# A change to a kernel

A Trainium2 kernel in raw Bass. Each change is traced through the code before it is run; then its result is given, and at the end why.

## The inputs

From the reference program:

~~~python
D_MODEL = 1024
BATCH = 1
SEQ = 256
DEPTH = 2
GRID_W = 64
CTX_LEN = 256
HEAD_DIM = 64
ATTN_WIDTH = D_MODEL // 2
N_Q_HEADS = ATTN_WIDTH // HEAD_DIM
N_KV_HEADS = 2
Q_GROUP = N_Q_HEADS // N_KV_HEADS
KV_WIDTH = N_KV_HEADS * HEAD_DIM
ATTN_SCALE = HEAD_DIM ** -0.5
Q_BLOCK = 128
ROPE_THETA = 10000.0
POOL_WINDOWS = (2, 4, 8, 16)
POOL_WIDTH = D_MODEL - ATTN_WIDTH
POOL_GROUP_DIM = POOL_WIDTH // len(POOL_WINDOWS)
IN_A_WIDTH = ATTN_WIDTH + 2 * KV_WIDTH + POOL_WIDTH
OUT_A_WIDTH = ATTN_WIDTH + POOL_WIDTH
CHUNK = 128
GMLP_WIDTH = D_MODEL
GMLP_GROUPS = 8
GMLP_GROUP_DIM = GMLP_WIDTH // GMLP_GROUPS
D_FF = 2816
N_MOD = 9
EPS = 1e-6
N_EVEN = (DEPTH + 1) // 2
N_ODD = DEPTH // 2
CHUNK_2 = 64
ROPE_BASE = 10000.0
RET_HEADS = 4
RET_DIM = 128
RET_VDIM = 128
ATT_HEADS = 8
ATT_DIM = 64
ATT_LEFT_CHUNKS = 8
REL_CLIP = 128
REL_SIZE = CHUNK_2 - 1 + REL_CLIP + 1
SB_HEADS = 16
SB_DIM = 64
SB_BLOCK = 128
N_EXPERTS = 16
N_GROUPS = 4
TOP_K = 2
D_EXPERT = 512
def setup_inputs(seed=0):
    out = dict(first_inputs(seed))
    for name, value in second_inputs(seed + 1).items():
        if name != "x":
            out[name + "_2"] = value
    return out
def setup_inputs(seed=0):
    import zlib
    import numpy as np
    out = dict(_drawn_inputs(seed))
    spreads = {}
    factors = {'qk_norm_g': 5.309,
     'norm1_g_2': 4.371,
     'att_q_norm_g_2': 5.34,
     'att_k_norm_g_2': 7.848,
     'att_rel_bias_2': 3.883}
    for name, (base, spread) in spreads.items():
        noise = np.random.default_rng([zlib.crc32(name.encode()), seed]).standard_normal(out[name].shape)
        drawn = base * np.exp(spread * noise) if base else spread * noise
        out[name] = __import__('jax').numpy.asarray(drawn.astype(out[name].dtype))
    for name, factor in factors.items():
        out[name] = (out[name] * factor).astype(out[name].dtype)
    return out
~~~

## The kernel

This version passes the check below. Parts that the changes do not touch are left out, as marked.

~~~python
from contextlib import ExitStack
import numpy as np
import concourse.bass as bass
from concourse import mybir
ALU = mybir.AluOpType
ACT = mybir.ActivationFunctionType
AX = mybir.AxisListType
F32 = mybir.dt.float32
F32R = mybir.dt.float32r
P = 128
D = 1024
KT = D // P
S = 256
# ... lines 14 to 18 left out
EPS = 1e-6
WINDOWS = (2, 4, 8, 16)
CH = 64
NE, NG, DE = 16, 4, 512
ET = DE // P
REL = 192
BIG = 1e30
# ... lines 26 to 31 stand in the diff
MOD_TILES = 30 * KT
N_FIRST, N_DUAL = 2, 3
ROW_TILE0 = (N_FIRST + N_DUAL) * KT
N_ROWS = 25
DOWN_ROWS = {0: (15, KT), 1: (15 + KT, 2)}
N_ROWS_C = 13
UNITS = (
    ("mod", N_FIRST * 4), ("up0", FT), ("down0", KT), ("a_in", 5), ("a_out", 4),
    ("up1", FT), ("down1", KT), ("up2", FT), ("down2", KT), ("c_in", 8), ("c_out", 4),
    ("up3", FT), ("down3", KT), ("e_in", 14), ("e_out", 4), ("moe0", NE * 6),
    ("o_in", 12), ("o_out", 4), ("moe1", NE * 6),
)
UNIT0 = {}
_u = 0
for _name, _n in UNITS:
    UNIT0[_name] = _u
# ... lines 48 to 56 left out
LIN0 = {"a_in": 0, "a_out": 5, "c_in": 9, "c_out": 17, "e_in": 21, "e_out": 35, "o_in": 39, "o_out": 51}
# ... lines 58 to 94 left out
FFNS = ((0, 0, 2), (2, 0, 8), (3, 72, 2), (5, 72, 8))
# ... lines 96 to 142 left out
    before = np.concatenate([strict, np.ones((P, P)), strict], 1)
    t["before"], t["after"] = before, (before - 1.0) * BIG
    return np.concatenate([np.asarray(t[k], np.float32).reshape(P, n) for k, n in _TABS], 1)
class Line:
    def __init__(self, eng, sem):
        self.eng, self.sem, self.n = eng, sem, 0
    def __call__(self, instruction):
        instruction.then_inc(self.sem, 1)
        self.n += 1
    def wait(self):
        self.eng.wait_ge(self.sem, self.n)
def repeat(eng, n, step, body, peel=0, tail=0):
# ... lines 155 to 167 left out
def wait(eng, sem, value):
    if not isinstance(value, int) or value > 0:
        eng.wait_ge(sem, value)
def row(ap, i):
    return ap[:, bass.ds(i, 1), :].rearrange("p a n -> p (a n)")
def program(nc, x_in, cols_in, tabs_in, pool_w_in, w_sp_in, b_sp_in, router_in, router_b_in, rel_in,
            mod_w, mod_dual, mod_rows, up_w, down_w, lin_w, moe_w, ext_dram, out):
    with ExitStack() as ctx:
        def sb(name, shape):
            return ctx.enter_context(nc.sbuf_tensor(name, shape, F32))
        def sem(name):
            return ctx.enter_context(nc.semaphore(name))
        def rounded(name, at, shape):
            return nc.alloc_sbuf_tensor_at(name, shape, F32R, offset=at)
# ... lines 182 to 187 stand in the diff
        h_parts = rounded("h_parts", H_at, [P, KT, 2 * S])
        H_LOW, H_HIGH = h_parts[:, :, 0:S], h_parts[:, :, S:2 * S]
        G_at = -(-nc.sbuf_base // 32) * 32
        G = sb("G", [P, FT, 2 * S])
        SG_at = -(-nc.sbuf_base // 32) * 32
        SG = sb("SG", [P, 4, BANK])
        CAT_at = -(-nc.sbuf_base // 32) * 32
# ... lines 195 to 213 left out
        rt, rs = roots[:, 0, :], roots[:, 1, :]
        cond_rows = sb("cond_rows", [P, N_ROWS, KT])
        over = ctx.enter_context(nc.sbuf_tensor("over", [1, 1], mybir.dt.int32))
        small = sb("small", [P, 64])
        eps = sb("eps", [P, 1])
        work = sb("work", [P, 24, 32])
# ... lines 220 to 225 stand in the diff
        act_line, dve_line = sem("act_line"), sem("dve_line")
        cond_ready, mods_ready = sem("cond_ready"), sem("mods_ready")
        rows_full = [sem(f"rows_full{k}") for k in range(4)]
        acc_steps, colsum_done, rows_taken = sem("acc_steps"), sem("colsum_done"), sem("rows_taken")
        sq_ready, ms_psum, rt_ready, xn_ready, h_ready = (
            sem(n) for n in ("sq_ready", "ms_psum", "rt_ready", "xn_ready", "h_ready"))
        silu_ready, g_ready, x_updated = sem("silu_ready"), sem("g_ready"), sem("x_updated")
        lin_ready = sem("lin_ready")
        hsq_ready, hms_psum, hrt_ready, hn_ready = (
            sem(n) for n in ("hsq_ready", "hms_psum", "hrt_ready", "hn_ready"))
        rot_psum, rot_ready = sem("rot_psum"), sem("rot_ready")
        pool_psum, pool_ready, poolw_psum = sem("pool_psum"), sem("pool_ready"), sem("poolw_psum")
        at_scores, at_max, at_exp, at_probs, at_tpsum, at_tready, at_out, at_kept = (
            sem(n) for n in ("at_scores", "at_max", "at_exp", "at_probs", "at_tpsum", "at_tready",
                             "at_out", "at_kept"))
        cat_ready = sem("cat_ready")
        v_sums, v_ready, sv_psum = sem("v_sums"), sem("v_ready"), sem("sv_psum")
        re_scores, re_decayed, re_out, re_kept = (
            sem(n) for n in ("re_scores", "re_decayed", "re_out", "re_kept"))
        sb_scores, sb_z, sb_zs, sb_log, sb_l, sb_lm, sb_sums, sb_w, sb_a, sb_out, sb_kept = (
            sem(n) for n in ("sb_scores", "sb_z", "sb_zs", "sb_log", "sb_l", "sb_lm", "sb_sums", "sb_w",
                             "sb_a", "sb_out", "sb_kept"))
        ro_psum, ro_scores, ro_masks, ro_ranks, ro_listed = (
            sem(n) for n in ("ro_psum", "ro_scores", "ro_masks", "ro_ranks", "ro_listed"))
        ht_psum, ht_ready, ht_low = sem("ht_psum"), sem("ht_ready"), sem("ht_low")
        w_high, w_low = sem("w_high"), sem("w_low")
        mo_sel, mo_gpsum, mo_ghigh, mo_gathered, mo_tpsum, mo_tready, mo_silu, mo_g = (
            sem(n) for n in ("mo_sel", "mo_gpsum", "mo_ghigh", "mo_gathered", "mo_tpsum", "mo_tready",
                             "mo_silu", "mo_g"))
        mo_gtpsum, mo_gthigh, mo_gtready, mo_yhigh, mo_y = (
            sem(n) for n in ("mo_gtpsum", "mo_gthigh", "mo_gtready", "mo_yhigh", "mo_y"))
        y_psum = sem("y_psum")
        rest = [{n: sem(f"rest{l}_{n}") for n in ("full0", "full1", "full2", "full3", "unit", "tpsum", "t",
                                                  "bpsum", "b", "silu", "weighted", "g")} for l in range(2)]
        dual_full = [sem(f"dual_full{k}") for k in range(2)]
        hr_ready, hb_psum = sem("hr_ready"), sem("hb_psum")
        dual_steps, dual_summed, scales_ready = sem("dual_steps"), sem("dual_summed"), sem("scales_ready")
        h_high, h_low = sem("h_high"), sem("h_low")
        stored, eps_ready = sem("stored"), sem("eps_ready")
        def tab(name):
            return tabs[:, TAB[name]]
        def col(name):
            return cols[:, COL[name]]
# ... lines 269 to 274 stand in the diff
        g_parts = rounded("g_parts", G_at, [P, FT, 2 * S])
        UP_HIGH = [g_parts[:, KT * i:KT * (i + 1), S:2 * S] for i in range(2)]
        IN_HIGH = [rounded(f"IN_HIGH{i}", G_at + (7168 + UW * i) * 4, [P, UW])[:, :] for i in range(2)]
        def by_tile(ap):
            return ap.rearrange("p (k c) -> p k c", k=KT)
        def scratch(at, *shape):
# ... lines 281 to 302 left out
        WIDE = GROUP * CAP
        HTH = rounded("HTH", CAT_at, [P, TT, D])
        HTL = (rounded("HTL0", CB_at + KT * WIDE * 4, [P, D]), rounded("HTL1", late_at + KT * WIDE * 4, [P, D]))
# ... lines 306 to 310 left out
        GXH, GXL = (rounded(name, G_at + (at + i * ET * CAP) * 4, [P, ET * CAP]) for i, name in enumerate(("GXH", "GXL")))
# ... lines 312 to 314 left out
        GATE, GT = sg_flat[:, 0:DE], sg_flat[:, DE:2 * DE]
# ... lines 316 to 319 left out
        def w_high_tiles(i):
            return (W_FLAT[i % 3][:, :].rearrange("p (k c) -> p k c", k=KT) if i % 3 < 2 else H_HIGH)
# ... lines 322 to 329 left out
            if not before.startswith("down"):
                return G[:, d, 0:N]
            return CAT[:, d, :] if N == S else SG[:, d, :] if d < 4 else cat_flat[:, (d - 4) * N:(d - 3) * N]
        def mean_squares(n):
            return PS[:, 0 if NORMS[n][5].startswith("moe") else 7, 0:NORMS[n][0]]
        block = ctx.enter_context(nc.Block())
# ... lines 336 to 341 stand in the diff
                return w[bass.ds(i, 1)].rearrange("a p n -> p (a n)")
            def stream(name, n, w, first, width=UW, peel=0):
                u0 = UNIT0[name]
                repeat(sp, n, SLOTS, lambda g, s, i: load(u0 + s, g, 1, i + (u0 + 1), width,
                                                          source(w, i + first)), peel)
            def up(f):
                lead, first = 2, UNIT0[f"up{f}"]
                for i in range(lead):
                    load(first + i, 0, 0, first + i + 1, UW, source(up_w, FT * f + i))
                for n, j0, rows, row0, dual in ups(f):
                    def body(g, s, i):
                        if not (isinstance(i, int) and j0 + i + lead >= FT):
                            load(first + lead + j0 + s, g, 0, i + (first + lead + j0 + 1), UW,
                                 source(up_w, i + (FT * f + j0 + lead)))
                        for k in dual_chunks(dual, s):
                            q = g * KT + k
                            wait(sp, dual_steps, q * 2 - 2)
                            sp.dma_start(DUAL_W[:, k % 2, :], source(mod_dual, q)).then_inc(dual_full[k % 2], 16)
                        for r, k in chunks(rows, s):
                            q = g * (KT * rows) + (KT * (row0 + r) + k)
                            wait(sp, acc_steps, q - 3)
                            sp.dma_start(ROWS_W[:, k % 4, :], source(mod_rows, q)).then_inc(rows_full[k % 4], 16)
                    repeat(sp, n, 4, body, peel=1 if f == 0 else 0)
            def down(f):
                u0, lead = UNIT0[f"down{f}"], 2
                r0, n_rows = DOWN_ROWS.get(f, (0, 0))
                if not n_rows:
                    stream(f"down{f}", KT, down_w, KT * f, FT * P)
                    return
                for i in range(lead):
                    load(u0 + i, 0, 0, u0 + i + 1, FT * P, source(down_w, KT * f + i))
                for i in range(KT):
                    if i + lead < KT:
                        load(u0 + i + lead, 0, 0, u0 + i + lead + 1, FT * P, source(down_w, KT * f + i + lead))
                    for k in range(KT if i < n_rows else 0):
# ... lines 377 to 382 stand in the diff
                sp.wait_ge(ro_listed, l + 1)
                with sp.If(sp.value_load(over[0:1, 0:1], min_val=0, max_val=1) > 0):
                    sp.wait_ge(unit_done, u0 + NE * 6)
                    def body(g, s, i):
                        wait(sp, sems["unit"], i - 3)
                        sp.dma_start(ring[:, s, 0:UW], source(moe_w, i + NE * 6 * l)).then_inc(sems[f"full{s}"], 16)
                    repeat(sp, NE * 6, SLOTS, body, peel=1)
                    sp.wait_ge(sems["unit"], NE * 6)
            stream("mod", N_FIRST * 4, mod_w, 0, peel=1)
            up(0)
            down(0)
            stream("a_in", 5, lin_w, LIN0["a_in"])
            stream("a_out", 4, lin_w, LIN0["a_out"])
            up(1)
            down(1)
            up(2)
            down(2)
            stream("c_in", 8, lin_w, LIN0["c_in"])
            stream("c_out", 4, lin_w, LIN0["c_out"])
            up(3)
# ... lines 403 to 413 stand in the diff
            sp.wait_ge(stored, 16)
        @block.tensor
# ... lines 416 to 422 stand in the diff
                    for k in range(KT):
                        last = mm(PS[:, 6, 2 * (ct + c):2 * (ct + c) + 2], w[:, k, c * P:(c + 1) * P],
                                  cond[:, k, 0:2], start=(k == 0), stop=(k == KT - 1))
                last.then_inc(unit_done, 1)
            def first_mods():
                u0 = UNIT0["mod"]
                pe.wait_ge(cond_ready, 1)
                for i in range(N_FIRST * 4):
# ... lines 431 to 433 left out
                    arrived(u0 + i)
                    mod_unit(u0 + i, 2 * i)
# ... lines 436 to 453 left out
            def norm(n):
                N = NORMS[n][0]
# ... lines 456 to 459 left out
            def up(f):
                N = NORMS[FFNS[f][0]][0]
# ... lines 462 to 464 left out
                for n, j0, rows, row0, dual in ups(f):
                    def body(g, s, i):
# ... lines 467 to 469 left out
                        else:
                            pe.wait_ge(w_low, i + (SPLIT0[f"up{f}"] + j0 + 1))
                        wait(pe, g_ready, i + (FT * f + j0 - depth + 1))
                        w = slot(u)
                        for h in range(2):
                            dst = PS[:, 2 * (s % 2) + h, :] if N > S else PS[:, s % 4, h * S:(h + 1) * S]
                            for k in range(KT):
                                if isinstance(i, int) and i + j0 == 0 and h == 0:
                                    (h_arrived if N > S else h_split)(FFNS[f][0], k)
                                if N == S:
                                    high = UP_HIGH[s % 2][:, k, h * P:(h + 1) * P]
                                    low = by_tile(ring_low[:, u % SLOTS, 0:UW])[:, k, h * P:(h + 1) * P]
# ... lines 482 to 486 left out
                        last.then_inc(unit_done, 1)
# ... lines 488 to 495 left out
            def down(f):
                N = NORMS[FFNS[f][0]][0]
                sides, u0 = N // S, UNIT0[f"down{f}"]
# ... lines 499 to 501 left out
                def body(g, s, i):
# ... lines 503 to 507 left out
                    last.then_inc(unit_done, 1)
# ... lines 509 to 511 left out
            def in_products(name, i, s, dst, weights_move, at, first):
                slot_i = (UNIT0[name] + i) % SLOTS
                if name in SPLIT0:
                    high, low = by_tile(IN_HIGH[s % 2]), by_tile(ring_low[:, slot_i, 0:UW])
# ... lines 516 to 525 left out
            def in_arrived(name, unit, g, s, i):
                if name in SPLIT0:
                    pe.wait_ge(w_low, i + (SPLIT0[name] + unit + 1))
# ... lines 529 to 551 left out
            def out_proj(name):
                u0 = UNIT0[name]
# ... lines 554 to 623 left out
            def mixer_a():
                u0 = UNIT0["a_in"]
# ... lines 626 to 694 left out
            def mixer_o():
                by_features("o_in", 8, 0, 0, 8)
                by_tokens("o_in", 4, 8, 8)
                pe.wait_ge(lin_ready, LIN_TILE0["o_in"] + 12)
# ... lines 699 to 730 left out
            def moe(l):
                u0, v0, e0 = UNIT0[f"moe{l}"], SPLIT0[f"moe{l}"], NE * l
# ... lines 733 to 754 left out
                def gather(g, d, bank):
                    for t in range(TT):
                        low = HTL[t][:, d * P:(d + 1) * P]
                        for i, h in enumerate((HTH[:, t, d * P:(d + 1) * P], low)):
                            last = mm(PS[:, bank, 0:WIDE], h, LIST[g % 2][:, t, :], start=(t + i == 0), stop=(t + i == TT))
                    last.then_inc(mo_gpsum, 1)
                def turn_list(e):
                    words = LIST_WORDS[e // GROUP % 2][:, :, e % GROUP * CAP:(e % GROUP + 1) * CAP]
                    for t in range(TT):
                        tr(PS[0:CAP, 3, t * P:(t + 1) * P], words[:, t, :], tab("ident"))
                    for t in range(TT):
                        last = mm(PS[0:CAP, 3, S:S + 1], words[:, t, :], work[:, 22, t * NE + e:t * NE + e + 1],
                                  start=(t == 0), stop=(t == TT - 1))
                    last.then_inc(mo_tpsum, 1)
                def scatter(e):
                    pe.wait_ge(mo_y, 2 * (e0 + e) + 2)
                    pe.wait_ge(mo_tready, e0 + e + 1)
                    for d in range(KT):
                        for i, y in enumerate((YGH, YGL)):
                            mm(PS[:, 4 + d // 2, (d % 2) * S:(d % 2 + 1) * S], y[0:CAP, d * P:(d + 1) * P],
                               LIST_T[0:CAP, e % 2, :], start=(e == 0 and d % 2 == 0 and i == 0),
                               stop=(e == NE - 1 and d % 2 == 1 and i == 1), skip_group_check=True)
                pe.wait_ge(mo_sel, 4 * l + 1)
                for d in range(KT):
                    if d >= 3:
# ... lines 780 to 835 stand in the diff
                                for i, (x, w) in enumerate(((GXH, high), (GXH, low), (GXL, high))):
                                    last = mm(PS[0:CAP, n, :].rearrange("p (a c) -> p a c", a=2), x[:, part_g],
# ... lines 838 to 843 stand in the diff
            def rest_pass(l):
                sems = rest[l]
                with pe.If(pe.value_load(over[0:1, 0:1], min_val=0, max_val=1) > 0):
                    comb = work[:, 17, :].rearrange("p (t e) -> p t e", t=TT)
                    for t in range(TT):
                        last = tr(PS[0:NE, 1, t * P:(t + 1) * P], comb[:, t, :], tab("ident"))
# ... lines 850 to 860 left out
                    def body(g, s, e):
                        for f in range(ET):
                            u = 6 * s + f
                            pe.wait_ge(sems[f"full{u % SLOTS}"], g * 48 + 16 * (u // SLOTS + 1))
# ... lines 865 to 870 left out
                            last.then_inc(sems["unit"], 1)
                        for h in range(2):
                            u = 6 * s + 4 + h
                            pe.wait_ge(sems[f"full{u % SLOTS}"], g * 48 + 16 * (u // SLOTS + 1))
# ... lines 875 to 881 left out
                            last.then_inc(sems["unit"], 1)
# ... lines 883 to 911 left out
        def _(act):
            line = Line(act, act_line)
            af = act.activation
# ... lines 915 to 917 left out
            def norm(n):
                N, base, shift, _, _, before = NORMS[n]
                load_table(SQRT)
                for d in range(KT):
                    wait(act, x_updated, UPDATES[before] - (KT - 1 - d) * (N // S) if n else 0)
                    af(squares(n, d), X[:, d, 0:N], ACT.Square).then_inc(sq_ready, 1)
# ... lines 924 to 926 left out
                af(rt[:, 0:N], mean_squares(n), ACT.Sqrt, bias=eps[:, 0:1]).then_inc(rt_ready, 1)
                if n == 0:
                    act.wait_ge(scales_ready, 2)
                def high(d):
                    act.wait_ge(h_ready, H_TILE0[n] + d + 1)
                    af(H_HIGH[:, d, :], H[:, d, 0:S], ACT.Copy).then_inc(h_high, 1)
                for d in range(KT):
                    act.wait_ge(xn_ready, KT * n + d + 1)
                    for j in range(N // S):
                        h = H[:, d, j * S:(j + 1) * S]
                        af(h, h, ACT.Identity, scale=NA[:, n, j, d:d + 1],
                           bias=mod_col(base, shift, d, j)).then_inc(h_ready, 1)
                    if n in H_SPLIT0 and d:
                        high(d - 1)
                if n in H_SPLIT0:
# ... lines 942 to 948 stand in the diff
                u = UNIT0[f"up{f}"] + s
                act.wait_ge(full[u % SLOTS], g * 16 + 16 * (u // SLOTS + 1))
                act.wait_ge(unit_done, i + (UNIT0[f"up{f}"] - 1))
                af(UP_HIGH[s % 2], by_tile(ring[:, u % SLOTS, 0:UW]), ACT.Copy).then_inc(w_high, 1)
            def up(f):
                N = NORMS[FFNS[f][0]][0]
                for n, j0, _, _, _ in ups(f):
                    def body(g, s, i):
                        if f and not (isinstance(i, int) and i + j0 + 1 >= FT):
                            split(f, g, s + j0 + 1, i + (j0 + 1))
                        act.wait_ge(unit_done, i + (UNIT0[f"up{f}"] + j0 + 1))
                        wait(act, g_ready, i + (FT * f + j0 - 3))
                        src = PS[:, 2 * (s % 2), :] if N > S else PS[:, s % 4, 0:S]
                        af(SG[:, s % 4, 0:N], src, ACT.Silu).then_inc(silu_ready, 1)
                    repeat(act, n, 4, body, peel=(1 if f == 0 else 0))
            def evacuate(name, tile, unit, dst, func=ACT.Copy):
                if name in SPLIT0 and unit + 1 < dict(UNITS)[name]:
                    split_in(name, unit + 1)
                act.wait_ge(unit_done, UNIT0[name] + unit + 1)
# ... lines 968 to 970 left out
                af(dst, src, func).then_inc(lin_ready, 1)
            def head_norm(which, src, sq):
                number, n, bank, _ = HEAD_NORMS[which]
                load_table(SQRT)
                for c in range(n):
                    w = slice(c * BANK, (c + 1) * BANK)
                    af(sq[:, w], src[:, w], ACT.Square).then_inc(hsq_ready, 1)
                act.wait_ge(hms_psum, number)
                af(work[:, 0, 0:8 * n], PS[:, bank, 0:8 * n], ACT.Sqrt, bias=eps[:, 0:1]).then_inc(hrt_ready, 1)
            def attention(which):
# ... lines 981 to 983 left out
                for s in range(19):
# ... lines 985 to 992 left out
                    if 2 <= s <= 17:
# ... lines 994 to 997 left out
                        af(PT[:, it % 2, 0:W], PS[:, 4 + it % 2, 0:W], ACT.Copy).then_inc(at_tready, 1)
                    if s >= 3 and (s - 3) % 4 == 3:
                        i = (s - 3) // 4
                        act.wait_ge(at_out, first + 4 * i + 4)
                        af(CAT[:, cat0 + i, :], PS[:, 6 + i % 2, 0:S], ACT.Copy).then_inc(at_kept, 1)
            def mixer_a():
# ... lines 1004 to 1011 left out
                for c in range(2):
                    af(A_POOLED[:, 2 * c:2 * c + 2, :], PS[:, 4 + c, :].rearrange("p (g n) -> p g n", g=2),
                       ACT.Copy).then_inc(pool_ready, 1)
                act.wait_ge(cat_ready, 1)
                attention("a")
            def mixer_c():
# ... lines 1018 to 1025 left out
                af(small[:, 18:20], small[:, 16:18], ACT.Sqrt, scale=1.0 / D, bias=eps[:, 0:1]).then_inc(v_sums, 1)
            def mixer_e():
# ... lines 1028 to 1037 left out
                for c in range(2):
                    act.wait_ge(re_out, 2 * c + 2)
                    af(E_T[:, c * BANK:(c + 1) * BANK], PS[:, 4 + c, :], ACT.Copy).then_inc(re_kept, 1)
# ... lines 1041 to 1044 left out
            def mixer_o():
# ... lines 1046 to 1050 left out
                for s in range(19):
                    if s < 16:
# ... lines 1053 to 1060 left out
                        af(e, e, ACT.Ln, bias=1.0).then_inc(sb_log, 1)
                    if 2 <= s <= 17:
# ... lines 1063 to 1065 left out
                        af(a, a, ACT.Exp).then_inc(sb_a, 1)
                    if s >= 3 and s % 2 == 0:
                        tile = (s - 3) // 2
                        act.wait_ge(sb_out, 2 * tile + 2)
                        af(CAT[:, tile, :], PS[:, 4 + tile % 2, 0:S], ACT.Copy).then_inc(sb_kept, 1)
            def moe(l):
                u0, e0 = UNIT0[f"moe{l}"], NE * l
                act.wait_ge(ro_psum, l + 1)
                af(work[:, 0, :], PS[:, 0, 0:TT * NE], ACT.Sigmoid).then_inc(ro_scores, 1)
                for c in range(4):
# ... lines 1076 to 1086 stand in the diff
                def listed(e):
                    act.wait_ge(mo_tpsum, e0 + e + 1)
                    af(LIST_T[0:CAP, e % 2, :], PS[0:CAP, 3, 0:S], ACT.Copy)
# ... lines 1090 to 1127 stand in the diff
                sems = rest[l]
                with act.If(act.value_load(over[0:1, 0:1], min_val=0, max_val=1) > 0):
                    act.wait_ge(sems["tpsum"], 1)
                    af(combT, PS[0:NE, 1, 0:S], ACT.Copy).then_inc(sems["t"], 1)
                    for c in range(8):
                        act.wait_ge(sems["bpsum"], c + 1)
                        af(CB[:, 2 * c:2 * c + 2, :], PS[:, c % 4, :].rearrange("p (e n) -> p e n", e=2), ACT.Copy)\
                            .then_inc(sems["b"], 1)
                    def body(g, s, e):
                        for f in range(ET):
                            act.wait_ge(sems["unit"], e * 6 + (f + 1))
                            wait(act, sems["weighted"], e * 4 + (f - 3))
                            af(SG[:, f, 0:S], PS[:, f, 0:S], ACT.Silu).then_inc(sems["silu"], 1)
# ... lines 1141 to 1148 left out
            af(cond[:, :, :].rearrange("p k c -> p (k c)"), col("c"), ACT.Silu).then_inc(cond_ready, 1)
# ... lines 1150 to 1152 left out
            af(cond_rows[:, N_ROWS_C:, :], c_cols[:, :, 2].unsqueeze(1).to_broadcast([P, N_ROWS - N_ROWS_C, KT]),
               ACT.Silu).then_inc(cond_ready, 1)
# ... lines 1155 to 1179 left out
        def _(pool):
# ... lines 1181 to 1187 left out
            for h in range(16):
# ... lines 1189 to 1192 left out
                pool.tensor_tensor(zs, z, tab("after"), ALU.add).then_inc(sb_zs, 1)
                pool.wait_ge(sb_l, h + 1)
                pool.tensor_tensor(lm, lm, tab("before"), ALU.mult).then_inc(sb_lm, 1)
        @block.vector
        def _(dve):
# ... lines 1198 to 1200 left out
            def take_mods(run, sem, value):
                a, b = MOD_RUNS[run]
                dve.wait_ge(sem, value)
# ... lines 1204 to 1220 left out
            def norm(n):
                N = NORMS[n][0]
# ... lines 1223 to 1229 left out
                for d in range(KT):
                    tt(H[:, d, 0:N], X[:, d, 0:N], rs[:, 0:N], ALU.mult).then_inc(xn_ready, 1)
# ... lines 1232 to 1240 left out
            def split(f, s, i):
                u = UNIT0[f"up{f}"] + s
                dve.wait_ge(w_high, i + (SPLIT0[f"up{f}"] + 1))
                tt(by_tile(ring_low[:, u % SLOTS, 0:UW]), by_tile(ring[:, u % SLOTS, 0:UW]), UP_HIGH[s % 2],
                   ALU.subtract).then_inc(w_low, 1)
            def up(f):
                N = NORMS[FFNS[f][0]][0]
# ... lines 1248 to 1294 left out
            def down(f):
                N = NORMS[FFNS[f][0]][0]
                _, base, gate = FFNS[f]
                u0 = UNIT0[f"down{f}"]
# ... lines 1299 to 1385 left out
            def mixer_c():
# ... lines 1387 to 1400 left out
                dve.tensor_tensor(CAT[:, :, :], C_T[:, :, :], C_U[:, :, :], ALU.mult).then_inc(cat_ready, 1)
# ... lines 1402 to 1421 left out
            def mixer_o():
                split_in("o_in", range(1, 12))
                for s in range(18):
                    if s < 16:
# ... lines 1426 to 1429 left out
                        ts(z, PS[:, s % 2, 0:384], 0.125, None, ALU.mult).then_inc(sb_z, 1)
                    if s >= 2:
# ... lines 1432 to 1435 left out
                        tt(o_work("a", h), o_work("zs", h), PS[:, 2 + h % 2, 0:384], ALU.subtract).then_inc(sb_w, 1)
# ... lines 1437 to 1442 left out
            def route(l):
# ... lines 1444 to 1479 left out
                for c in range(4):
                    n = slice((c % 2) * BANK, (c % 2 + 1) * BANK)
                    dve.wait_ge(ht_ready, 4 * l + c + 1)
                    tt(HTL[c // 2][:, n], PS[:, 4 + c, :], HTH[:, c // 2, n], ALU.subtract).then_inc(ht_low, 1)
# ... lines 1484 to 1492 left out
                line(ts(over[:, :], w2(20)[0:1, 0:1], CAP + 0.5, None, ALU.is_gt))
                step(ts(w(17), w(23), CAP - 0.5, None, ALU.is_gt))
                tt(w(17), w(17), w(22), ALU.mult).then_inc(ro_listed, 1)
            def moe(l):
                u0, v0, e0 = UNIT0[f"moe{l}"], SPLIT0[f"moe{l}"], NE * l
                route(l)
                dve.wait_ge(ro_listed, l + 1)
                def lists(g):
                    if g >= 2:
                        dve.wait_ge(mo_tpsum, e0 + GROUP * (g - 1))
                    for t in range(TT):
                        at = t * NE + GROUP * g
                        last = tt(LIST[g % 2][:, t, :].rearrange("p (e n) -> p e n", e=GROUP),
# ... lines 1506 to 1515 stand in the diff
                    w = slice(d * WIDE, (d + 1) * WIDE)
                    tt(HXL[g % 2][:, w], PS[:, bank, 0:WIDE], HXH[g % 2][:, w], ALU.subtract).then_inc(mo_gathered, 1)
                def outputs(e):
                    for n in range(2):
                        dve.wait_ge(mo_yhigh, 2 * (e0 + e) + n + 1)
# ... lines 1521 to 1556 stand in the diff
                for d in range(KT):
                    stt(out=X[:, d, 0:S], in0=PS[:, 4 + d // 2, (d % 2) * S:(d % 2 + 1) * S],
                        scalar=mod_col(144 + 48 * l, 5, d, 0), in1=X[:, d, 0:S], op0=ALU.mult, op1=ALU.add)\
                        .then_inc(x_updated, 1)
            def rest_pass(l):
                sems = rest[l]
                with dve.If(dve.value_load(over[0:1, 0:1], min_val=0, max_val=1) > 0):
                    def body(g, s, e):
                        for f in range(ET):
                            dve.wait_ge(sems["silu"], e * 4 + (f + 1))
                            tt(SG[:, f, S:2 * S], SG[:, f, 0:S], row(CB, e), ALU.mult).then_inc(sems["weighted"], 1)
                            dve.wait_ge(sems["weighted"], e * 4 + (f + 1))
                            wait(dve, sems["unit"], e * 6 - 6)
# ... lines 1570 to 1617 left out
def kernel(**inputs):
# ... lines 1619 to 1648 left out
    moe = np.empty((2, NE, 6, P, UW), np.float32)
# ... lines 1650 to 1670 left out
~~~

## The check

Each version is built for the chip and then run in the instruction-level simulator with its race detector on. The run must end, and the outputs must be finite and agree with the reference within bounds. A version can fail by a data race, a semaphore race, a deadlock, NaN or inf, wrong values, a read of memory that it has not written, or a refusal by the build. The simulator fills memory that was never written with NaN and refuses most reads of bytes that still belong to an earlier tile.

## Change 1, to the kernel above

~~~diff
--- before.py
+++ after.py
@@ -26,6 +26,12 @@
 UW = KT * 2 * P
 CAP = 96
 GROUP = 4
+MOE_SLOTS = 5
+MOE_ORDER = [(0, i) for i in range(4)]
+for _e in range(1, NE):
+    MOE_ORDER += [(_e, 0), (_e, 1), (_e - 1, 4), (_e - 1, 5), (_e, 2), (_e, 3)]
+MOE_ORDER += [(NE - 1, 4), (NE - 1, 5)]
+MOE_AT = {unit: _p for _p, unit in enumerate(MOE_ORDER)}
 SLOTS = 4
 BANK = 512
 SQRT, EXP_LN = 3, 6
@@ -182,6 +188,8 @@
         ring_at = -(-nc.sbuf_base // 32) * 32
         ring = sb("ring", [P, SLOTS, FT * P])
         ring_low = rounded("ring_low", ring_at, [P, SLOTS, FT * P])
+        moe_ring = nc.alloc_sbuf_tensor_at("moe_ring", [P, MOE_SLOTS, UW], F32, offset=ring_at)
+        moe_low = rounded("moe_low", ring_at, [P, MOE_SLOTS, UW])
         X = sb("X", [P, KT, 2 * S])
         H_at = -(-nc.sbuf_base // 32) * 32
         H = sb("H", [P, KT, 2 * S])
@@ -220,6 +228,7 @@
         combT = rs[0:NE, 0:S]
         PS = ctx.enter_context(nc.psum_tensor("PS", [P, 8, BANK], F32))
         full = [sem(f"weights_full{s}") for s in range(SLOTS)]
+        moe_full = [sem(f"moe_full{s}") for s in range(MOE_SLOTS)]
         unit_done = sem("unit_done")
         ld_first, ld_rest, ld_ext = sem("ld_first"), sem("ld_rest"), sem("ld_ext")
         ext_ready, ext_stored = sem("ext_ready"), sem("ext_stored")
@@ -269,6 +278,14 @@
         def mod_col(base, m, d, j):
             at = base + m * KT + d
             return M[:, at, j:j + 1]
+        def landed(u):
+            return 16 * ((u - (6 * NE if u >= UNIT0["o_in"] else 0)) // SLOTS + 1)
+        def moe_slot(l, p):
+            return (6 * NE * l + p) % MOE_SLOTS
+        def moe_landed(l, p):
+            return 16 * ((6 * NE * l + p) // MOE_SLOTS + 1)
+        MOE_TAKES = (0, 1, 2, 2, 3)
+        O_IN_TAKES = (95, 92, 93, 94)
         def slot(u, k=KT):
             return ring[:, u % SLOTS, 0:UW].rearrange("p (k c) -> p k c", k=k)
         g_flat = G[:, :, :].rearrange("p a b -> p (a b)")
@@ -336,6 +353,8 @@
         @block.sync
         def _(sp):
             def load(u, g, turns, count, width, src):
+                if u >= UNIT0["o_in"] and u < UNIT0["o_in"] + SLOTS:
+                    count = UNIT0["moe0"] + SLOTS + 1 + O_IN_TAKES[u % SLOTS]
                 wait(sp, unit_done, count - SLOTS)
                 sp.dma_start(ring[:, u % SLOTS, 0:width], src).then_inc(full[u % SLOTS], 16)
             def source(w, i):
@@ -377,6 +396,13 @@
                         q = (r0 + i) * KT + k
                         sp.wait_ge(acc_steps, q - 3)
                         sp.dma_start(ROWS_W[:, k % 4, :], source(mod_rows, q)).then_inc(rows_full[k % 4], 16)
+            def moe(l):
+                u0 = UNIT0[f"moe{l}"]
+                for p, (e, i) in enumerate(MOE_ORDER):
+                    free = u0 + p - MOE_SLOTS + 1 if p >= MOE_SLOTS else u0 - SLOTS + MOE_TAKES[moe_slot(l, p)] + 1
+                    sp.wait_ge(unit_done, free)
+                    sp.dma_start(moe_ring[:, moe_slot(l, p), :], moe_w[6 * (NE * l + e) + i])\
+                        .then_inc(moe_full[moe_slot(l, p)], 16)
             def rest_pass(l):
                 sems = rest[l]
                 u0 = UNIT0[f"moe{l}"]
@@ -403,11 +429,11 @@
             down(3)
             stream("e_in", 14, lin_w, LIN0["e_in"])
             stream("e_out", 4, lin_w, LIN0["e_out"])
-            stream("moe0", NE * 6, moe_w, 0)
+            moe(0)
             rest_pass(0)
-            stream("o_in", 12, lin_w, LIN0["o_in"])
+            stream("o_in", 12, lin_w, LIN0["o_in"], peel=1)
             stream("o_out", 4, lin_w, LIN0["o_out"])
-            stream("moe1", NE * 6, moe_w, NE * 6)
+            moe(1)
             rest_pass(1)
             sp.wait_ge(x_updated, UPDATES["moe1"])
             sp.dma_start(out, X[:, :, 0:S]).then_inc(stored, 16)
@@ -416,7 +442,7 @@
         def _(pe):
             mm, tr = pe.matmul, pe.transpose
             def arrived(u, g=0, turns=0):
-                pe.wait_ge(full[u % SLOTS], g * (16 * turns) + 16 * (u // SLOTS + 1))
+                pe.wait_ge(full[u % SLOTS], g * (16 * turns) + landed(u))
             def mod_unit(u, ct):
                 w = slot(u)
                 for c in range(2):
@@ -780,56 +806,37 @@
                         pe.wait_ge(mo_gathered, 32 * l + d - 2)
                     gather(0, d, d % 3)
                 turn_list(0)
-                for e in range(NE):
+                def unit(e, i):
+                    p = MOE_AT[e, i]
+                    pe.wait_ge(w_low, v0 + p + 1)
+                    return w_high_tiles(p), by_tile(moe_low[:, moe_slot(l, p), :])
+                def gate_up(e, f):
                     group, part = e // GROUP, e % GROUP
-                    more = group + 1 < NE // GROUP
-                    if part == 0:
-                        pe.wait_ge(mo_gathered, 32 * l + KT * (group + 1))
-                    cols_x = [slice(k * WIDE + part * CAP, k * WIDE + (part + 1) * CAP) for k in range(KT)]
                     XH, XL = HXH[group % 2], HXL[group % 2]
+                    high, low = unit(e, f)
+                    if 4 * (e0 + e) + f >= 2:
+                        pe.wait_ge(mo_g, 4 * (e0 + e) + f - 1)
+                    for k in range(KT):
+                        x = slice(k * WIDE + part * CAP, k * WIDE + (part + 1) * CAP)
+                        for i, (a, w) in enumerate(((XH, high), (XH, low), (XL, high))):
+                            last = mm(PS[0:CAP, 2, (f % 2) * S:(f % 2 + 1) * S], a[:, x], w[:, k, :],
+                                      start=(k + i == 0), stop=(k + i == KT + 1))
+                    last.then_inc(unit_done, 1)
+                def turn_products(e):
+                    pe.wait_ge(mo_g, 4 * (e0 + e) + 4)
+                    pe.wait_ge(mo_tready, e0 + e + 1)
                     for f in range(ET):
-                        u = u0 + 6 * e + f
-                        pe.wait_ge(w_low, v0 + 6 * e + f + 1)
-                        if f == 1:
-                            pe.wait_ge(mo_tready, e0 + e + 1)
-                        if 4 * (e0 + e) + f >= 2:
-                            pe.wait_ge(mo_g, 4 * (e0 + e) + f - 1)
-                        high, low = w_high_tiles(f), by_tile(ring_low[:, u % SLOTS, 0:UW])
-                        for k in range(KT):
-                            for i, (x, w) in enumerate(((XH, high), (XH, low), (XL, high))):
-                                last = mm(PS[0:CAP, 2 + f % 2, 0:2 * P], x[:, cols_x[k]], w[:, k, :],
-                                          start=(k + i == 0), stop=(k + i == KT + 1))
-                        last.then_inc(unit_done, 1)
-                        if f == 1 and e:
-                            scatter(e - 1)
-                    if more:
-                        if part == 0:
-                            pe.wait_ge(mo_sel, 4 * l + group + 2)
-                        if e:
-                            pe.wait_ge(mo_y, 2 * (e0 + e) - 1)
-                        gather(group + 1, 2 * part, 0)
-                    pe.wait_ge(mo_g, 4 * (e0 + e) + 4)
-                    for f in range(ET):
-                        last = tr(PS[:, 2, f * CAP:(f + 1) * CAP], GT[0:CAP, f * P:(f + 1) * P],
+                        last = tr(PS[:, 3, f * CAP:(f + 1) * CAP], GT[0:CAP, f * P:(f + 1) * P],
                                   tab("ident")[0:CAP, 0:CAP])
                     last.then_inc(mo_gtpsum, 1)
-                    if more:
-                        if e:
-                            pe.wait_ge(mo_y, 2 * (e0 + e))
-                        gather(group + 1, 2 * part + 1, 1)
-                    if e + 1 < NE:
-                        turn_list(e + 1)
+                def down_products(e):
+                    group, part = e // GROUP, e % GROUP
+                    if group + 1 < NE // GROUP:
+                        pe.wait_ge(mo_gathered, 32 * l + KT * (group + 1) + 2 * part + 2)
                     pe.wait_ge(mo_gtready, e0 + e + 1)
                     for h in range(2):
-                        u = u0 + 6 * e + 4 + h
-                        pe.wait_ge(w_low, v0 + 6 * e + h + 5)
-                        high, low = w_high_tiles(4 + h), by_tile(ring_low[:, u % SLOTS, 0:UW])
+                        high, low = unit(e, 4 + h)
                         for n in range(2):
-                            if h == 0:
-                                if more:
-                                    pe.wait_ge(mo_gathered, 32 * l + KT * (group + 1) + 2 * part + n + 1)
-                                elif e:
-                                    pe.wait_ge(mo_y, 2 * (e0 + e) + n - 1)
                             for f in range(2):
                                 part_g = slice((2 * h + f) * CAP, (2 * h + f + 1) * CAP)
                                 cut = slice(4 * f + 2 * n, 4 * f + 2 * n + 2)
@@ -838,6 +845,31 @@
                                               w[:, cut, :], start=(h + f + i == 0),
                                               stop=(h + f + i == 4), skip_group_check=True)
                         last.then_inc(unit_done, 1)
+                pe.wait_ge(mo_gathered, 32 * l + KT)
+                for e in range(NE):
+                    group, part = e // GROUP, e % GROUP
+                    if part == 0:
+                        pe.wait_ge(mo_gathered, 32 * l + KT * (group + 1))
+                    gate_up(e, 0)
+                    if e:
+                        turn_products(e - 1)
+                    gate_up(e, 1)
+                    if e:
+                        down_products(e - 1)
+                    gate_up(e, 2)
+                    if e:
+                        pe.wait_ge(mo_gtready, e0 + e)
+                        turn_list(e)
+                    gate_up(e, 3)
+                    if e:
+                        scatter(e - 1)
+                    if group + 1 < NE // GROUP:
+                        if part == 0:
+                            pe.wait_ge(mo_sel, 4 * l + group + 2)
+                        gather(group + 1, 2 * part, 0)
+                        gather(group + 1, 2 * part + 1, 1)
+                turn_products(NE - 1)
+                down_products(NE - 1)
                 scatter(NE - 1)
                 rest_pass(l)
                 mm(PS[:, 0, 0:2], tab("zeros"), tabs[:, 0:2], start=True, stop=True).then_inc(y_psum, 1)
@@ -942,7 +974,7 @@
                     high(KT - 1)
             def split_in(name, i):
                 u = UNIT0[name] + i
-                act.wait_ge(full[u % SLOTS], 16 * (u // SLOTS + 1))
+                act.wait_ge(full[u % SLOTS], landed(u))
                 act.wait_ge(unit_done, max(UNIT0[name], u - 1))
                 af(IN_HIGH[i % 2], ring[:, u % SLOTS, 0:UW], ACT.Copy).then_inc(w_high, 1)
             def split(f, g, s, i):
@@ -1076,11 +1108,12 @@
                     act.wait_ge(ht_psum, 4 * l + c + 1)
                     af(HTH[:, c // 2, (c % 2) * BANK:(c % 2 + 1) * BANK], PS[:, 4 + c, :], ACT.Copy)\
                         .then_inc(ht_ready, 1)
-                def split(e, i):
-                    u = u0 + 6 * e + i
-                    act.wait_ge(full[u % SLOTS], 16 * (u // SLOTS + 1))
-                    act.wait_ge(unit_done, u - 2)
-                    af(w_high_tiles(i), by_tile(ring[:, u % SLOTS, 0:UW]), ACT.Copy).then_inc(w_high, 1)
+                def split(p):
+                    if p >= 6 * NE:
+                        return
+                    act.wait_ge(moe_full[moe_slot(l, p)], moe_landed(l, p))
+                    act.wait_ge(unit_done, u0 + p - 2 if p >= 3 else u0)
+                    af(w_high_tiles(p), by_tile(moe_ring[:, moe_slot(l, p), :]), ACT.Copy).then_inc(w_high, 1)
                 def gathered(g, d, bank):
                     act.wait_ge(mo_gpsum, 32 * l + KT * g + d + 1)
                     af(HXH[g % 2][:, d * WIDE:(d + 1) * WIDE], PS[:, bank, 0:WIDE], ACT.Copy).then_inc(mo_ghigh, 1)
@@ -1090,38 +1123,47 @@
                     af(PLACE_W[0:CAP, e % 2:e % 2 + 1], PS[0:CAP, 3, S:S + 1], ACT.Copy).then_inc(mo_tready, 1)
                 def outputs(e):
                     act.wait_ge(mo_tready, e0 + e + 1)
-                    act.wait_ge(unit_done, u0 + 6 * e + 6)
+                    act.wait_ge(unit_done, u0 + MOE_AT[e, 5] + 1)
                     for n in range(2):
                         af(YGH[0:CAP, n * BANK:(n + 1) * BANK], PS[0:CAP, n, :], ACT.Copy,
                            scale=PLACE_W[0:CAP, e % 2:e % 2 + 1]).then_inc(mo_yhigh, 1)
-                split(0, 0)
-                split(0, 1)
+                def gate(e, f):
+                    act.wait_ge(unit_done, u0 + MOE_AT[e, f] + 1)
+                    if 4 * (e0 + e) + f >= 4:
+                        act.wait_ge(mo_g, 4 * (e0 + e) + f - 3)
+                    af(GATE[0:CAP, f * P:(f + 1) * P], PS[0:CAP, 2, (f % 2) * S:(f % 2) * S + P], ACT.Silu)\
+                        .then_inc(mo_silu, 1)
+                def turned(e):
+                    act.wait_ge(mo_gtpsum, e0 + e + 1)
+                    af(GXH[:, :], PS[:, 3, 0:ET * CAP], ACT.Copy).then_inc(mo_gthigh, 1)
+                split(0)
+                split(1)
+                split(2)
                 for d in range(KT):
                     gathered(0, d, d % 3)
                 listed(0)
                 for e in range(NE):
                     group, part = e // GROUP, e % GROUP
-                    more = group + 1 < NE // GROUP
+                    gate(e, 0)
                     if e:
+                        turned(e - 1)
+                    split(MOE_AT[e, 0] + 3)
+                    gate(e, 1)
+                    split(MOE_AT[e, 1] + 3)
+                    if e:
+                        split(MOE_AT[e - 1, 4] + 3)
                         outputs(e - 1)
-                    for f in range(ET):
-                        if f < 3:
-                            split(e, f + 2)
-                        act.wait_ge(unit_done, u0 + 6 * e + f + 1)
-                        if 4 * (e0 + e) + f >= 4:
-                            act.wait_ge(mo_g, 4 * (e0 + e) + f - 3)
-                        af(GATE[0:CAP, f * P:(f + 1) * P], PS[0:CAP, 2 + f % 2, 0:P], ACT.Silu).then_inc(mo_silu, 1)
-                    split(e, 5)
-                    if more:
+                        split(MOE_AT[e - 1, 5] + 3)
+                    gate(e, 2)
+                    if e:
+                        listed(e)
+                    split(MOE_AT[e, 2] + 3)
+                    gate(e, 3)
+                    split(MOE_AT[e, 3] + 3)
+                    if group + 1 < NE // GROUP:
                         gathered(group + 1, 2 * part, 0)
-                    act.wait_ge(mo_gtpsum, e0 + e + 1)
-                    af(GXH[:, :], PS[:, 2, 0:ET * CAP], ACT.Copy).then_inc(mo_gthigh, 1)
-                    if more:
                         gathered(group + 1, 2 * part + 1, 1)
-                    if e + 1 < NE:
-                        listed(e + 1)
-                        split(e + 1, 0)
-                        split(e + 1, 1)
+                turned(NE - 1)
                 outputs(NE - 1)
                 rest_pass(l)
             def rest_pass(l):
@@ -1506,10 +1548,11 @@
                                   tab("iota").unsqueeze(1).to_broadcast([P, GROUP, CAP]),
                                   work[:, 23, at:at + GROUP].unsqueeze(2).to_broadcast([P, GROUP, CAP]), ALU.is_equal)
                     last.then_inc(mo_sel, 1)
-                def split(e, i):
-                    u = u0 + 6 * e + i
-                    dve.wait_ge(w_high, v0 + 6 * e + i + 1)
-                    tt(by_tile(ring_low[:, u % SLOTS, 0:UW]), by_tile(ring[:, u % SLOTS, 0:UW]), w_high_tiles(i),
+                def split(p):
+                    if p >= 6 * NE:
+                        return
+                    dve.wait_ge(w_high, v0 + p + 1)
+                    tt(by_tile(moe_low[:, moe_slot(l, p), :]), by_tile(moe_ring[:, moe_slot(l, p), :]), w_high_tiles(p),
                        ALU.subtract).then_inc(w_low, 1)
                 def gathered(g, d, bank):
                     dve.wait_ge(mo_ghigh, 32 * l + KT * g + d + 1)
@@ -1521,36 +1564,44 @@
                         w = slice(n * BANK, (n + 1) * BANK)
                         stt(out=YGL[0:CAP, w], in0=PS[0:CAP, n, :], scalar=PLACE_W[0:CAP, e % 2:e % 2 + 1],
                             in1=YGH[0:CAP, w], op0=ALU.mult, op1=ALU.subtract).then_inc(mo_y, 1)
+                def gated(e, f):
+                    dve.wait_ge(mo_silu, 4 * (e0 + e) + f + 1)
+                    w = slice(f * P, (f + 1) * P)
+                    if f == 0 and e0 + e:
+                        dve.wait_ge(mo_gtpsum, e0 + e)
+                    tt(GT[0:CAP, w], GATE[0:CAP, w], PS[0:CAP, 2, (f % 2) * S + P:(f % 2) * S + 2 * P], ALU.mult)\
+                        .then_inc(mo_g, 1)
+                def turned(e):
+                    dve.wait_ge(mo_gthigh, e0 + e + 1)
+                    tt(GXL[:, :], PS[:, 3, 0:ET * CAP], GXH[:, :], ALU.subtract).then_inc(mo_gtready, 1)
                 lists(0)
-                split(0, 0)
-                split(0, 1)
+                split(0)
+                split(1)
                 for d in range(KT):
                     gathered(0, d, d % 3)
+                split(2)
                 for e in range(NE):
                     group, part = e // GROUP, e % GROUP
-                    more = group + 1 < NE // GROUP
+                    gated(e, 0)
                     if e:
+                        turned(e - 1)
+                    split(MOE_AT[e, 0] + 3)
+                    gated(e, 1)
+                    split(MOE_AT[e, 1] + 3)
+                    if e:
+                        split(MOE_AT[e - 1, 4] + 3)
                         outputs(e - 1)
-                    for f in range(ET):
-                        if f < 3:
-                            split(e, f + 2)
-                        dve.wait_ge(mo_silu, 4 * (e0 + e) + f + 1)
-                        w = slice(f * P, (f + 1) * P)
-                        if f == 0 and e0 + e:
-                            dve.wait_ge(mo_gtpsum, e0 + e)
-                        tt(GT[0:CAP, w], GATE[0:CAP, w], PS[0:CAP, 2 + f % 2, P:2 * P], ALU.mult).then_inc(mo_g, 1)
-                        if f == 1 and more and part == 0:
-                            lists(group + 1)
-                    split(e, 5)
-                    if more:
+                        split(MOE_AT[e - 1, 5] + 3)
+                    if part == 0 and group + 1 < NE // GROUP:
+                        lists(group + 1)
+                    gated(e, 2)
+                    split(MOE_AT[e, 2] + 3)
+                    gated(e, 3)
+                    split(MOE_AT[e, 3] + 3)
+                    if group + 1 < NE // GROUP:
                         gathered(group + 1, 2 * part, 0)
-                    dve.wait_ge(mo_gthigh, e0 + e + 1)
-                    tt(GXL[:, :], PS[:, 2, 0:ET * CAP], GXH[:, :], ALU.subtract).then_inc(mo_gtready, 1)
-                    if more:
                         gathered(group + 1, 2 * part + 1, 1)
-                    if e + 1 < NE:
-                        split(e + 1, 0)
-                        split(e + 1, 1)
+                turned(NE - 1)
                 outputs(NE - 1)
                 rest_pass(l)
                 dve.wait_ge(y_psum, l + 1)
~~~

### Trace

1. The diff, in order.
 - MOE_ORDER interleaves the six units of each expert; MOE_AT gives the position.
 - `moe_ring` and `moe_low` lay five slots of UW words over `ring`.
 - Five `moe_full` semaphores are added.
 - `landed`, `moe_slot`, `moe_landed`, MOE_TAKES and O_IN_TAKES are added.
 - SP: `load` gets a special count for the first four o_in units; `moe(l)` replaces `stream`; o_in is peeled.
 - PE: `arrived` uses `landed`; gate/up products move from banks 2 and 3 to the two halves of bank 2; the transposes move to bank 3; the expert order is pipelined.
 - ACT and DVE: `split(p)`, `gate`/`gated` and `turned` follow the new order.

2. Unit numbers. The ring index is 4×FT×P words, with D_FF 2816 giving FT = 22 (the `IN_HIGH` end, 7168+4096 = 11264 = 22×512, agrees). Running UNITS: up0 8, down0 30, a_in 38, a_out 43, up1 47, down1 69, up2 77, down2 99, c_in 107, c_out 115, up3 119, down3 141, e_in 149, e_out 163, moe0 167, o_in 263, o_out 275, moe1 279. Both 167 and 279 leave 3 modulo 4.

3. Space: 5×2048 = 10240 words against 4×2816 = 11264, so the overlay stays inside `ring`. Ring slots hold UW words at 0, 2816, 5632, 8448; moe slots start at 0, 2048, 4096, 6144, 8192. Overlaps: moe 0 with ring 0; moe 1 with ring 1; moe 2 with rings 1 and 2; moe 3 with ring 2; moe 4 with ring 3.

4. Does the o_in takeover wait for the right moe positions? For l = 0, positions 91 to 95 lie in moe slots 1, 2, 3, 4, 0. Ring 0 needs position 95, ring 1 needs 92, ring 2 needs 93, ring 3 needs 94. `O_IN_TAKES = (95, 92, 93, 94)` is exactly that, and the wait becomes `moe0 + 1 + take`, which is the completion of that position. `landed` subtracts 96 units, 24 loads per slot: unit 263 on slot 3 becomes 167, giving 16×42, after 41 loads for units 3 to 163. Both agree.

5. Does the moe takeover of ring wait for the right e_out units? The line is `free = u0 + p - MOE_SLOTS + 1 if p >= MOE_SLOTS else u0 - SLOTS + MOE_TAKES[moe_slot(l, p)] + 1`, with takes (0, 1, 2, 2, 3). For p = 0, l = 0: slot 0, take 0, free = 164. A unit k is finished when `unit_done` is at least k+1, as the ordinary load wait `count - SLOTS` shows, so 164 promises units up to 163. Unit 163 is in ring slot 163 % 4 = 3. Ring slot 0, under moe slot 0, holds unit 164, and that needs 165.

6. The same for the others: p = 1 waits for 165, but ring slot 1 holds unit 165 and needs 166; p = 2 waits for 166, but ring slot 2 holds unit 166 and needs 167; p = 3 has the same shortfall. Only p = 4 (167) is safe. The takes would fit a u0 divisible by 4. For moe1, p = 0 is on moe slot 1: free = 277, while ring slot 1 holds unit 277, needing 278. So SP may issue a DMA over e_out weights that the PE has not finished reading. The body of `out_proj` is left out, but the loads put these units at `u % SLOTS`, and no printed SP line adds another wait between the e_out stream and `moe(0)`.

7. Later moe reuse: p ≥ 5 waits for `u0 + p - 4`, so position p-5 is complete; its DVE subtraction precedes that product through w_low. This closes.

8. PSUM. `gate_up(e, f)` writes `PS[0:CAP, 2, (f % 2) * S:(f % 2 + 1) * S]`. What holds the PE off bank 2 while f-1 is read? The wait is `mo_g, 4 * (e0 + e) + f - 1`, only the reader of f-2. For e = 0, f = 1 of the first layer there is no wait on the f = 0 readers at all: ACT `gate(0, 0)` starts at completion of unit 0 and reads columns 0 to 127 of bank 2, while the PE writes columns 256 to 511 of the same bank and partitions. w_low for position 1 is already produced by an early `split(1)`, so it adds no order.

9. The old code put f and f+1 in banks `2 + f % 2`. Disjoint columns do not help: the Trainium skill's PSUM page says a TensorE write and a ScalarE or VectorE access to one bank and quadrant at the same time raises a collision, even on disjoint columns. ACT's `gate(e, 1)` against DVE's `gated(e, 0)` is a second pair on that bank: gate 1 waits for `unit_done` and `mo_g` at 4e-2, not for `gated(e, 0)`.

10. Could the overlap merely clear accumulation bits? `start` of f = 1 clears the bits of the whole bank, but group f = 0 has finished accumulating, so its data stays. No value fault arises there.

11. Could the new order deadlock? With a = MOE_AT[e, 0], PE runs a, transposes, a+1, downs a+2 and a+3, then a+4 and a+5. ACT splits a+3 after gate 0, a+4 after gate 1 and then a+5, which waits for position a+2 done. Position a+2 was split after gate 3 of expert e-1, and `mo_gtready` comes from `turned(e-1)` on DVE, ahead of these. `outputs(e-1)` needs only a+3. Tail splits past 95 return. The cycle is not there.

12. Bank 3: `turn_products` waits `mo_tready` before overwriting the list transposes, and `turn_list(e)` waits `mo_gtready` at e0+e, after both readers. Banks 0 and 1: the gathers follow `scatter(e-1)`, which waits `mo_y`, and `down_products` waits `mo_gathered`. Those hold.

13. Weighing: nothing printed refuses the build. The first fault met is the early DMA into the ring at the end of e_out, where a write to words 0 to 2047 is unordered with the PE's read of unit 164. Shortly afterwards bank 2 is shared by PE, ACT and DVE without order in every expert. Both are unordered accesses, so the forecast is a data race.

Verdict before the run: it fails with a data race (chance of passing: 4 in 100).

### Result

The version failed with a data race.

~~~text
RaceCondition: Single-core race (core 0)
WRITE(moe_ring_50) without proper synchronization with prior op READ(ring) which is PE instruction #6324, but this WRITE is only synchronized with PE instructions through #6323. The current op is SDMA packets on HWDGE queue of SP (qSPDynamicHW) engines 0,1,2,3,4,5,6,7,8,9,10,11,12,13,14,15 (#391 on engine 0).
Prior Instruction I-6880 :  PE Matmult wait:S[weights_full0]>=672 out=[dt.float32@PS_set+512:[[4096, 128], [1, 256]]] in=[dt.float32@CAT_set:[[2048, 128], [1, 256]], dt.float32@ring_set:[[11264, 128], [1, 128]]] start_tensor_calc=True stop_tensor_calc=False tile_size=(128, 128) tile_position=(0, 0) 
Current Instruction I-1198 :  SP DMACopy wait:S[unit_done]>=164 out=[dt.float32@moe_ring_50_set:[[10240, 128], [1, 2048]]] in=[dt.float32@moe_w_set:[[2048, 128], [1, 2048]]] queue=qSPDynamicHW mode=Copy oob_is_err=True cce_op=AluOpType.bypass single_packet=False ant_dge_precooked=True  update:S[moe_full0]+=16
~~~

## Trying a fix

Steps 5 and 6: `S[unit_done]>=164` on I-1198 is `free` for p = 0; READ #6324 (`weights_full0>=672`, 16×42) belongs to unit 164. MOE_TAKES needs the 167/279 residue, (1, 2, 3, 3, 0). Also mended: step 8's bank 2, and `load`'s test catching later o_in rounds.

~~~diff
--- before.py
+++ after.py
@@ -285,5 +285,5 @@
         def moe_landed(l, p):
             return 16 * ((6 * NE * l + p) // MOE_SLOTS + 1)
-        MOE_TAKES = (0, 1, 2, 2, 3)
+        MOE_TAKES = (1, 2, 3, 3, 0)
         O_IN_TAKES = (95, 92, 93, 94)
         def slot(u, k=KT):
@@ -354,5 +354,5 @@
         def _(sp):
             def load(u, g, turns, count, width, src):
-                if u >= UNIT0["o_in"] and u < UNIT0["o_in"] + SLOTS:
+                if isinstance(count, int) and UNIT0["o_in"] < count <= UNIT0["o_in"] + SLOTS:
                     count = UNIT0["moe0"] + SLOTS + 1 + O_IN_TAKES[u % SLOTS]
                 wait(sp, unit_done, count - SLOTS)
@@ -815,6 +815,6 @@
                     XH, XL = HXH[group % 2], HXL[group % 2]
                     high, low = unit(e, f)
-                    if 4 * (e0 + e) + f >= 2:
-                        pe.wait_ge(mo_g, 4 * (e0 + e) + f - 1)
+                    if 4 * (e0 + e) + f >= 1:
+                        pe.wait_ge(mo_g, 4 * (e0 + e) + f)
                     for k in range(KT):
                         x = slice(k * WIDE + part * CAP, k * WIDE + (part + 1) * CAP)
~~~

The first five loads now wait for every e_out or o_out unit beneath them. `stream` passes u0 + s in every round, so testing `count` keeps the special wait to the peeled o_in units. Each gate product now waits for the previous `gated`, ordering bank 2; that `gated` needs only earlier PE work, so no cycle appears. Left-out bodies of `repeat` and the buffers behind W_FLAT remain the risk. Chance of passing: 80 in 100.

The patched version passed the check.

The run confirms that the patched order passes the check; the patched version was not run on a chip. The `MOE_TAKES` line cures the reported race. The `mo_g` wait gives up the overlap of one gate product with the previous product's readers. That wait and the `count` test were not run alone, so neither is proven. The `count` test rests on `repeat`, whose body is left out: it supposes that `s` starts again each round, which makes the test needed, and that the peeled round gives integer counts, which makes it apply.

## Why change 1 failed

The rule broken is the message's: a DMA into the ring must wait for the last PE read of every byte that it overwrites. Before the change, `stream` loaded unit 168 into ring slot 0 after `unit_done` reached 169 − 4 = 165, which covers unit 164.

A chip can be harmed too: the Trainium skill's architecture page calls unsynchronized concurrent access to one memory a real hazard, and here weights may be overwritten before use.

The trace in hindsight. The forecast was right. Step 5 decided it, with the wait of 164 against the needed 165; step 6's moe1 count, 277 against 278, also holds (not run).

Steps 1 and 4 miss a likely fault (not run). Step 1's "a special count for the first four o_in units" is likely false: the test is on `u`, `stream` passes `u0 + s`, and `s` appears to repeat over turns, so later o_in loads would get the same old count. The body of `repeat` is left out. The patched version tests `count` instead.

Steps 8 and 9 named shared bank 2 (not reached by the failing run); the patched version keeps the bank shared and orders its users through `mo_g`. The result settles step 6's doubt over `out_proj`: PE reads unit 164 from ring.

To carry over. When a ring is overlaid by one with other slots, each first load must be ordered after the last read of every old unit whose bytes it overwrites. A count that names a single unit has to be worked out from the actual first unit number modulo the old slot count, at every place where the takeover occurs.
